# A change to a kernel

A Trainium2 kernel in raw Bass. Each change is traced through the code before it is run; then its result is given, and at the end why.

## The inputs

From the reference program:

~~~python
D_MODEL = 1024
BATCH = 1
SEQ = 512
DEPTH = 1
NSA_HEADS = 8
NSA_KV_GROUPS = 2
NSA_HEAD_DIM = 64
CMP_LEN = 32
CMP_STRIDE = 16
CMP_HIDDEN = 128
SLC_LEN = 64
N_SELECT = 16
WINDOW = 512
Q_BLOCK = 128
FORCE_SCORE = 1e4
HGRN_HEADS = 4
HGRN_KEY_DIM = 128
HGRN_VAL_DIM = 128
HGRN_CHUNK = 64
D_FF = -(-8 * D_MODEL // (3 * 256)) * 256
RMS_EPS = 1e-6
NSA_WIDTH = NSA_HEADS * NSA_HEAD_DIM
NSA_KV_WIDTH = NSA_KV_GROUPS * NSA_HEAD_DIM
HGRN_KEY_WIDTH = HGRN_HEADS * HGRN_KEY_DIM
HGRN_VAL_WIDTH = HGRN_HEADS * HGRN_VAL_DIM
MIX_WIDTH = NSA_WIDTH + HGRN_VAL_WIDTH
IN_SIZES = (NSA_WIDTH,) + (NSA_KV_WIDTH,) * 6 + (3 * NSA_HEADS, HGRN_KEY_WIDTH, HGRN_KEY_WIDTH, HGRN_VAL_WIDTH, HGRN_VAL_WIDTH)
IN_WIDTH = sum(IN_SIZES)
DEPTH_2 = 2
CHUNK = 64
EPS = 1e-6
ROPE_THETA = 10000.0
SB_HEAD_DIM = 64
SB_WIDTH = D_MODEL // 2
SB_HEADS = SB_WIDTH // SB_HEAD_DIM
DF_HEAD_DIM = 64
DF_WIDTH = D_MODEL - SB_WIDTH
DF_HEADS = DF_WIDTH // (2 * DF_HEAD_DIM)
D_FF_2 = 4 * D_MODEL
def setup_inputs(seed=0):
    out = dict(first_inputs(seed))
    for name, value in second_inputs(seed + 1).items():
        if name != "x":
            out[name + "_2"] = value
    return out
def setup_inputs(seed=0):
    import zlib
    import numpy as np
    out = dict(_drawn_inputs(seed))
    spreads = {}
    factors = {'norm_mix': 3.627,
     'q_norm': 8.0,
     'k_norm': 8.0,
     'hgrn_o_norm': 6.555,
     'norm_ffn': 3.841,
     'attn_norm_2': 5.419,
     'subln_norm_2': 64.0,
     'lam_q2_2': 29.674,
     'mlp_norm_2': 11.608,
     'final_norm_2': 8.019,
     'lam_q1_2': 4.921,
     'lam_k1_2': 5.487}
    for name, (base, spread) in spreads.items():
        noise = np.random.default_rng([zlib.crc32(name.encode()), seed]).standard_normal(out[name].shape)
        drawn = base * np.exp(spread * noise) if base else spread * noise
        out[name] = jnp.asarray(drawn.astype(out[name].dtype))
    for name, factor in factors.items():
        out[name] = (out[name] * factor).astype(out[name].dtype)
    return out
~~~

## The kernel

This version passes the check below. Parts that the changes do not touch are left out, as marked.

~~~python
from contextlib import ExitStack
import numpy as np
import concourse.bass as bass
from concourse import mybir
F32 = mybir.dt.float32
F32R = mybir.dt.float32r
BF16 = mybir.dt.bfloat16
U32 = mybir.dt.uint32
ALU = mybir.AluOpType
ACT = mybir.ActivationFunctionType
AX = mybir.AxisListType
P = 128
D = 1024
T = 512
KC = D // P
NB = T // P
FF1 = 2816
FF2 = 4096
EPS = 1e-6
NEG = -1e30
RING = 4
LO_PARTS = 4
RAW = 3
CONST_W = [("ident", 128), ("o1024", 128), ("cols", 8), ("ones", 128), ("bd64", 128), ("o128", 128),
           ("m_sb", 128), ("m_causal", 128), ("m_chunk", 128), ("cmp_add", 128),
           ("cmp_mul", 128), ("restart", 512), ("lev", 768), ("cos", 512), ("sin", 512)]
CONST_AT = {}
# ... lines 28 to 31 left out
CW = _at
EARLY = CONST_AT["ones"][0]
LATE = CONST_AT["cos"][0]
R_NM, R_NF, R_AN, R_FN, R_MN, R_LB = 0, 8, 16, 32, 40, 56
R_ON, R_SL, R_QN, R_KN, R_LQ, R_LK, R_PK, R_PV, NROWS = 64, 65, 67, 68, 71, 73, 75, 91, 107
C_Q, C_KC, C_VC, C_KS, C_VS, C_KW, C_VW, C_G = 0, 512, 640, 768, 896, 1024, 1152, 1280
C_HQ, C_HF, C_HI, C_HG = 1304, 1816, 2328, 2840
LEVELS = (32, 16, 8, 4, 2, 1)
LAMBDA_INIT = (0.8 - 0.6 * float(np.exp(-0.3 * 0)), 0.8 - 0.6 * float(np.exp(-0.3 * 1)))
def shape_constants():
    c = np.zeros((P, CW), np.float32)
    def put(name, a):
        at, w = CONST_AT[name]
        c[:, at:at + w] = np.asarray(a, np.float32).reshape(P, w)
# ... lines 46 to 61 left out
    for a, m in enumerate(LEVELS):
        s, q = i[:, None], i[None, :]
        lev[:, a] = (s // (2 * m) == q // (2 * m)) & (s % (2 * m) < m) & (q % (2 * m) >= m)
    put("lev", lev)
    inv = (np.float32(1.0) / (np.float32(10000.0) ** (np.arange(0, 64, 2, dtype=np.float32) / np.float32(64)))).astype(np.float32)
    ang = (np.arange(T, dtype=np.float32)[None, :] * inv[(i % 32), None]).astype(np.float32)
    put("cos", np.cos(ang))
    put("sin", np.sin(ang) * np.where(i % 64 < 32, -1.0, 1.0)[:, None].astype(np.float32))
    cols = np.zeros((P, 8))
    cols[:, 0] = EPS
    put("cols", cols)
    return c
EVENTS = {
    "setup": dict(M_fill=1, M_dve=1), "setup2": dict(M_fill=1, M_dve=1),
    "params1": dict(prm=1), "params2": dict(M_fill=1, M_act=1), "first": dict(),
    "xin": dict(S_fill=1, S_act=1, xh=1, xl=1), "xsq": dict(x_sq=1), "xdiag": dict(x_diag=1), "split": dict(), "split2": dict(), "loads": dict(), "cmpc": dict(cmp_c=1),
    "prep": dict(sq=1, xh=1, xl=1),
    "norm": dict(M_fill=1, M_act=1, rstd=1),
    "mmA": dict(), "mmB": dict(unit=1), "mmK": dict(),
    "resid": dict(acc=1),
    "evc": dict(acc=1, cmp_t=1),
    "cmp1": dict(M_fill=1, M_dve=1, g_in=1, g_e=1, g_ok=1),
    "cmp2k": dict(M_fill=1, M_dve=1, sq=1),
    "cmp3k": dict(M_fill=1, M_act=1, nq_r=1, kc_ok=1),
    "cmp2v": dict(M_fill=1, M_dve=1),
    "nq": dict(acc=1, sq=1), "nq2": dict(M_fill=1, M_act=1, nq_r=1, nq_ok=1),
    "vt": dict(acc=1), "vt2": dict(M_fill=1, M_dve=1),
    "ga": dict(acc=1, ga_x=1, ga_ok=1), "ga2": dict(M_fill=1, M_dve=1, g_ok2=1),
    "ca1": dict(S_fill=1, S_dve=1, c_x=1, c_e=1), "ca2": dict(c_ok=1),
    "cb": dict(S_fill=1, S_act=1, S_dve=1),
    "cv": dict(pv=1),
# ... lines 93 to 114 left out
def events_of(item):
    kind = item[0]
    if kind == "mmK":
        return dict(unit=1) if item[2] == KC - 1 else {}
    if kind == "mmP":
        return dict(unit=1) if item[4] == len(item[1]["ks"]) else {}
    if kind == "d3" and item[1] == 3:
        return dict(S_fill=1, S_act=1)
    return EVENTS[kind]
def marks_of(item):
    kind = item[0]
    if kind == "resid":
        return dict(xt_ok="acc")
    if kind == "mixo":
        return dict(mixed="ul")
# ... lines 130 to 132 left out
        return dict(p_scaled="n_ok")
# ... lines 134 to 138 left out
        return dict(pt1_read="pv")
# ... lines 140 to 146 left out
        return dict(s4="pv")
# ... lines 148 to 156 left out
        return dict(at_read="O_fill", o_sq="O_act")
    if kind == "on1":
        return dict(on_oy="o_y")
    if kind == "on2":
        return dict(oy_read="ul")
    if kind == "rope":
        return dict(rope_ok="rp")
    if kind == "sbk":
        return dict(sbk_ok="acc")
# ... lines 166 to 168 left out
        return dict(hk_ok="M_dve", hd_read="M_fill")
    if kind == "cb":
        return dict(pct_a="S_act", pct_d="S_dve")
    if kind == "fg3":
        return dict(hb_ok="si_ok")
# ... lines 174 to 176 left out
        return dict(T0_free="T_dve")
# ... lines 178 to 184 left out
        return dict(hu="T_fill")
    if kind == "hu2":
        return dict(T0_free="T_dve", T1_free="T_dve")
    if kind == "hn1":
        return dict(T0_free="T_dve", oy="o_y")
    if kind == "ca2":
        return dict(cmp_ok="c_ok")
# ... lines 192 to 200 left out
def mm(unit):
    return [("mmA", unit), ("mmB", unit)]
def unit(w, col, x, ks=tuple(range(8)), first=False, **kw):
    return dict(w=w, col=col, x=x, ks=tuple(ks), first=first, **kw)
def produced(items):
    return tuple(it[-1] for it in items if it[0] in ("mixo", "on2", "hn2"))
ORDER = [
# ... lines 208 to 247 left out
def periods(order, last):
    out = [(kind, t + ahead, *rest) for t in range(-1, 5) for kind, ahead, *rest in order if 0 <= t + ahead < 4]
    return [it for it in out if it not in last] + last
def with_early(attn, units):
    out = []
    for n, it in enumerate(attn):
        if it[0] == "early":
            _, a, lo = it
            it = ("mmP", dict(units[a], early=len(produced(attn[n:]))), a, lo, lo + 1)
        out.append(it)
    return out
def rest_of(units, c, attn):
    began = len({it[2] for it in attn if it[0] == "mmP"})
    done = max([it[4] for it in attn if it[0] == "mmP" and it[2] == c], default=0)
    return ([("mmP", dict(units[c], more=c + 2 < began), 0, done, KC)] if done else mm(units[c])) + \
        [("resid", c, units[c]["bank"] if done else 0)]
X, SQ, HI = (lambda c: ("x", c)), (lambda h: ("xsq", h)), (lambda n: ("split", n))
MM = lambda n, *ks: [("m", n, k) for k in ks]
HEAD = [X(0), X(1), HI(0), X(2), SQ(0), HI(1), *MM(0, 0, 1), X(3), *MM(0, 2), X(4), *MM(1, 0, 1), SQ(1), X(5),
        *MM(1, 2), *MM(0, 3), *MM(1, 3), X(6), *MM(0, 4), *MM(1, 4), X(7), ("split2", 2), *MM(0, 5), *MM(1, 5), ("xdiag",), ("split2", 3),
        *MM(0, 6), *MM(1, 6), ("norm",), *MM(0, 7), *MM(1, 7)]
LO_HEAD = [(0, 0), (0, 1), (1, 0), (1, 1), (0, 2), (1, 2), (0, 3), (1, 3)]
def block1():
    s = []
    def u(col, **kw):
        return unit("w_in", col, "h", **kw)
    pair = (u(C_KC), u(C_VC))
    s += [("setup",), ("first", pair)]
    for step in HEAD:
        if step[0] == "x":
            s.append(("xin", step[1], ("vec", R_NM + step[1])))
        elif step[0] == "m":
            s.append(("mmK", pair, step[2], step[1]))
        else:
            s.append(step)
    s += [("evc", 0), ("evc", 1), ("setup2",)]
    s += [("mmA", u(C_KS)), ("mmB", u(C_KS)), ("nq", 4)]
    s += [("mmA", u(C_VS)), ("loads",), ("nq2", 4, R_KN + 1), ("mmB", u(C_VS)), ("vt",)]
    s += [("mmA", u(C_KW)), ("cmpc",), ("cmp1", 0), ("mmB", u(C_KW)), ("vt2", "vs"), ("nq", 5)]
    s += [("mmA", u(C_VW)), ("nq2", 5, R_KN + 2), ("cmp2k",), ("mmB", u(C_VW)), ("vt",)]
    s += [("mmA", u(C_G)), ("cmp3k",), ("params1",), ("cmp1", 1), ("mmB", u(C_G)), ("vt2", "vw"), ("ga",)]
    cols = {"hi": C_HI, "hg": C_HG, "hf": C_HF, "hq": C_HQ}
    attn = []
    for kind, i, *rest in periods(ORDER, LAST1):
        if kind in ("mmA", "mmB"):
            attn.append((kind, u(C_Q, pair=i) if rest[0] == "q" else u(cols[rest[0]] + 128 * i)))
        elif kind == "hn2":
            attn.append(("hn2", i, 4 + i))
        elif kind == "nq2":
            attn.append(("nq2", i, R_QN))
        elif kind in ("silu", "silu2"):
            attn.append((kind, rest[0], i))
        elif kind in ("vt", "vt2"):
            attn.append((kind, *rest))
        else:
            attn.append((kind, i, *rest))
    attn[8:8] = [("ga2",)]
    attn[4:4] = [("cmp2v",)]
    attn[1:1] = [("params2",)]
    order = produced(attn)
    w_out = [unit("w_out", 128 * c, "u", order, first=(c < 4), mixrows=True, bank=c) for c in range(KC)]
    attn = with_early(attn, w_out)
    s += attn
    for c in range(KC):
        s += rest_of(w_out, c, attn) + [("prep", c, ("vec", R_NF + c))]
    def ffn_round(nc_, r, last):
        out = []
        for c in range(nc_):
            out += mm(unit("w_gate_up", 1024 * r + 128 * c, "h", first=(c == 0 and r == 0)))
            out += ([("norm",)] if c == 0 and r == 0 else []) + [("gate",)]
            out += mm(unit("w_gate_up", FF1 + 1024 * r + 128 * c, "h")) + [("up", c)]
        for c in range(KC):
            out += mm(unit("w_down", 128 * c, "u", range(nc_), first=(c == 0), k0=8 * r))
            out += [("resid", c)]
            if last:
                out.append(("prep", c, ("vec", R_AN + c)))
        return out
    s += [("rotary",)] + ffn_round(8, 0, False) + ffn_round(8, 1, False) + ffn_round(6, 2, True)
    return s
def units_of(items):
    return sum(events_of(it).get("unit", 0) for it in items)
def block2(layer, behind=0):
    s = [("lay",)]
    def u(col, **kw):
        return unit("w_in_2", col, "h", k0=8 * layer, **kw)
# ... lines 333 to 335 left out
        if kind in ("mmA", "mmB"):
# ... lines 337 to 342 left out
        elif kind in ("vt", "vt2", "dfr", "rope"):
# ... lines 344 to 352 left out
    def ffn_round(r, last):
        out = []
        for c in range(8):
            out += mm(unit("w_ff1_2", 1024 * r + 128 * c, "h", first=(c == 0 and r == 0), k0=8 * layer))
            out += ([("norm",)] if c == 0 and r == 0 else []) + [("relu", c)]
        for c in range(KC):
            out += mm(unit("w_ff2_2", 128 * c, "u", first=(c == 0), k0=32 * layer + 8 * r)) + [("resid", c)]
            if last:
                out.append(("prep", c, ("cur", c)))
        return out
# ... lines 363 to 367 left out
    def down(n):
        return unit("w_ff2_2", P * ((last + n) % RING if n < RING else n), "u", k0=32 * layer + 24)
# ... lines 370 to 381 left out
def whole():
    s = block1() + block2(0)
    return s + block2(1, units_of(s))
class Walk:
    def __init__(self, eng, me):
        self.e, self.me = eng, me
        self.base, self.own = {}, 0
    def at(self, key, k=0):
        return self.base.get(key, 0) + k
    def begun(self, key, k=0):
        return self.at(key, k) > 0
    def chained(self):
        self.own += 1
        return self.at(self.me, self.own)
    def over(self, item):
        for name, n in events_of(item).items():
            self.base[name] = self.base.get(name, 0) + n
        for name, key in marks_of(item).items():
            self.base[name] = self.base[key]
        self.base[self.me] = self.base.get(self.me, 0) + self.own
        self.own = 0
def walk(w, items, stage):
    for item in items:
        stage(w, item)
        w.over(item)
SEMS = ["act", "dve", "unit", "whi", "wlo", "acc", "land0", "land1", "land2", "swap",
# ... lines 408 to 412 left out
LANDED = 96
def build(nc, dram, out):
    sched = whole()
    with ExitStack() as ctx:
        def sb(name, shape, dt=F32):
            return ctx.enter_context(nc.sbuf_tensor(name, shape, dt))
        def pb(name, shape):
            return ctx.enter_context(nc.psum_tensor(name, shape, F32))
        sems = {n: ctx.enter_context(nc.semaphore("s_" + n)) for n in SEMS}
# ... lines 422 to 428 left out
        cst = sb("cst", [P, CW])
# ... lines 430 to 434 left out
        W = sb("W", [P, 12832])
        accs, S, TT = pb("accs", [P, 2, T]), pb("S", [P, 2, T]), pb("TT", [P, 2, T])
        O, M = pb("O", [P, T]), pb("M", [P, T])
        def con(name):
            at, w = CONST_AT[name]
            return cst[:, at:at + w]
        def cut(at, n):
            return W[:, at:at + n]
        def cut3(at, a, b):
            return W[:, at:at + a * b].rearrange("p (a b) -> p a b", b=b)
# ... lines 445 to 456 left out
        xin = cut3(0, NB, D)
        sq2 = (sq[:, :], vT[:, :])
        q4 = cut3(0, 4, T)
        kts = [cut(3072, T), cut(3584, T)]
        vs = {"vs": cut3(4096, NB, P), "vw": cut3(4608, NB, P)}
        PTb, pct = [cut3(1024, 2, T), cut3(2048, 2, T)], cut3(2048, 2, T)
        HD, HK, HS, HQD = cut3(5120, 2, T), cut3(7680, NB, P), cut3(8192, 7, P), cut(9088, T)
        HA = cst[:, LATE:LATE + T].rearrange("p (b n) -> p b n", n=P)
# ... lines 465 to 470 left out
        kc2 = [cut3(9600, 3, T), cut3(11136, 3, T)]
# ... lines 472 to 480 left out
        L_AT, R_AT, WT_AT, AT_AT = (6144, 5120), 4096, 6912, 10240
# ... lines 482 to 488 left out
        tsum = small[:, 94:102]
        ssc, scb, scr = nsm[:, 0:8], nsm[:, 8:12], nsm[:, 12:16]
        def pt_view(at, qb):
            return W[:, at + P * qb:at + P * qb + 384 * (qb + 1)].rearrange("p (k c) -> p k c", c=384)[:, :, 0:P]
        def wt_view(qb):
            v = W[:, WT_AT + P * qb:WT_AT + P * qb + P]
            return bass.AP(v.tensor, v.offset, [list(v.ap[0]), [1664, 2], [384, qb + 1], [1, P]])
        def backwards(t):
            return bass.AP(t.tensor, t.offset + t.shape[-1] - 1, [list(t.ap[0]), [-1, t.shape[-1]]])
        def pt_rows(at, kb):
            return W[:, at + 512 * kb:at + 512 * kb + T - P * kb]
        def hrows(g):
            return slice(64 * g, 64 * g + 64)
        def sides(left, right, m):
            step = right.offset - left.offset
            return bass.AP(left.tensor, left.offset, [list(left.ap[0]), [2 * m, T // (2 * m)], [step + m, 2], [1, m]])
        def gates_of(i, s):
            return G24.rearrange("p b (g h s) -> p b g h s", g=2, s=3)[:, :, :, i, s]
        def rsq(n):
            return q4[:, 1] if n >= 4 else vT[:, :]
# ... lines 509 to 535 left out
            def load_x(n):
                c = slice(256 * n, 256 * n + 256)
                x4 = dram["x"].rearrange("a (b p) d -> p (a b) d", p=P)
                sp.dma_start(xin[:, :, c], x4[:, :, c]).then_inc(sems[f"ld_x{n}"], 16)
# ... lines 540 to 570 left out
                    sp.wait_ge(sems["S_fill"], at("S_fill"))
# ... lines 572 to 586 left out
        def _(pool):
            w = Walk(pool, "pool")
            at, begun, chained = w.at, w.begun, w.chained
            def part_lo(ahead, n):
                unit_no = w.base.get("unit", 0) + ahead
                slot, ks = unit_no % RING, slice(KC // LO_PARTS * n, KC // LO_PARTS * (n + 1))
                hi, lo = (XhW[:, ahead - RING], XlW[:, ahead - RING]) if ahead >= RING else (whi[:, slot], wlo[:, slot])
                pool.tensor_tensor(lo[:, ks], raw[:, unit_no % RAW, ks], hi[:, ks].bitcast(F32), ALU.subtract).then_inc(sems["wlo"], 1)
            def split_lo(ahead):
                pool.wait_ge(sems["whi"], at("unit", ahead + 1))
                if begun("unit", ahead + 1 - RING):
                    pool.wait_ge(sems["unit"], at("unit", min(0, ahead + 1 - RING)))
                for n in range(LO_PARTS):
                    part_lo(ahead, n)
# ... lines 601 to 618 left out
        def _(act):
            w = Walk(act, "act")
            at, begun, chained = w.at, w.begun, w.chained
            A = act.activation
            def split_hi(ahead, late=False):
                n = w.base.get("unit", 0) + ahead
                slot = n % RING
                if begun("unit", ahead + 1 - RING):
                    act.wait_ge(sems["unit"], at("unit", min(0, ahead + 1 - RING) if late else ahead + 1 - RING))
                act.wait_ge(sems[f"land{n % RAW}"], LANDED * (n // RAW + 1))
                A(XhW[:, ahead - RING] if ahead >= RING and late else whi[:, slot], raw[:, n % RAW], ACT.Copy).then_inc(sems["whi"], 1)
            def gain(where):
                kind, n = where
                return vec[:, n:n + 1] if kind == "vec" else cur[:, n:n + 1]
            def stage(w, item):
                kind = item[0]
                if kind == "setup":
# ... lines 636 to 645 left out
                    for h in range(2):
                        c = slice(64 * h, 64 * h + 64)
                        act.dma_start(rows[R_QN:R_QN + 1, c], dram["q_norm"]).then_inc(v, 16)
                        act.dma_start(rows[R_KN:R_KN + 3, c], dram["k_norm"][0]).then_inc(v, 16)
                elif kind == "xin":
                    _, c, g = item
                    act.wait_ge(sems["S_fill"], at("S_fill", 1))
                    A(xT[:, c], S[:, c % 2, :], ACT.Copy).then_inc(sems["S_act"], 1)
                    act.wait_ge(sems["S_act"], at("S_act", 1))
                    act.wait_ge(sems["M_dve"], 1)
                    A(Xh[:, c], xT[:, c], ACT.Copy, scale=gain(g)).then_inc(sems["xh"], 1)
                    act.wait_ge(sems["xh"], at("xh", 1))
                elif kind == "split":
                    split_hi(item[1])
                elif kind == "params1":
                    act.wait_ge(sems["prm"], at("prm", 1))
                    A(t4b, t4b, ACT.Exp).then_inc(sems["act"], 1)
                    act.wait_ge(sems["act"], chained())
                    A(t4c, t4c, ACT.Exp).then_inc(sems["act"], 1)
                    act.wait_ge(sems["act"], chained())
                elif kind == "params2":
                    act.wait_ge(sems["M_fill"], at("M_fill", 1))
                    A(le, M[:, 0:4], ACT.Exp).then_inc(sems["M_act"], 1)
                    act.wait_ge(sems["M_act"], at("M_act", 1))
                elif kind == "mmA":
                    split_hi(2)
                elif kind == "mmP":
                    if item[3] == 0 and item[2] < 2:
                        split_hi(2 + item[2])
                    elif item[4] == KC and item[1]["more"]:
                        split_hi(4)
                elif kind == "split2":
                    split_hi(item[1])
                elif kind == "prep":
                    _, c, g = item
                    if begun("acc"):
                        act.wait_ge(sems["acc"], at("acc"))
                    act.wait_ge(sems["S_dve"], at("S_dve"))
                    if begun("xl"):
                        act.wait_ge(sems["xl"], at("xl"))
                    A(sq[:, :], xT[:, c], ACT.Square).then_inc(sems["sq"], 1)
                    act.wait_ge(sems["sq"], at("sq", 1))
                    A(Xh[:, c], xT[:, c], ACT.Copy, scale=gain(g)).then_inc(sems["xh"], 1)
                    act.wait_ge(sems["xh"], at("xh", 1))
                elif kind == "norm":
                    act.wait_ge(sems["M_fill"], at("M_fill", 1))
                    if begun("acc"):
                        act.wait_ge(sems["acc"], at("acc"))
                    act.wait_ge(sems["xl"], at("xl"))
                    A(rstd[:, :], M[:, :], ACT.Ln, bias=eps).then_inc(sems["M_act"], 1)
                    act.wait_ge(sems["M_act"], at("M_act", 1))
                    A(rstd[:, :], rstd[:, :], ACT.Exp, scale=-0.5).then_inc(sems["rstd"], 1)
                    act.wait_ge(sems["rstd"], at("rstd", 1))
                elif kind == "evc":
                    n = item[1]
                    t, v = q4[:, 3 - n], sems[f"cmp_dma{n}"]
                    act.wait_ge(sems["cmp_t"], at("cmp_t", 1))
                    act.dma_start(kc2[n][64:128, 0, 0:T - 1], t[0:64, 1:T]).then_inc(v, 16)
                    act.dma_start(kc2[n][0:64, 1, :], t[64:128, :]).then_inc(v, 16)
                elif kind == "cmp1":
                    act.wait_ge(sems["g_in"], at("g_in", 1))
# ... lines 707 to 728 left out
                elif kind == "nq":
                    n = item[1]
                    act.wait_ge(sems["acc"], at("acc", 1))
                    act.wait_ge(sems["xl"], at("xl"))
                    act.wait_ge(sems["M_fill"], at("M_fill"))
                    A(sq[:, :], (q4[:, n % 2] if n < 4 else kts[n - 4]), ACT.Square).then_inc(sems["sq"], 1)
# ... lines 735 to 750 left out
                    act.wait_ge(sems["S_fill"], at("S_fill", 1))
                    if begun("pt1_read"):
                        act.wait_ge(sems["pv"], at("pt1_read"))
                    A(pct[0:31, 0], S[0:31, 0, :], ACT.Copy).then_inc(sems["S_act"], 1)
                    act.wait_ge(sems["S_act"], at("S_act", 1))
                elif kind == "n1":
# ... lines 757 to 760 left out
                        act.wait_ge(sems["S_fill"], at(f"P{qb}_free"))
                    for g in range(2):
                        A(probs[qb][:, g, 0:n], S[:, g, 0:n], ACT.Exp, bias=nmx[:, c + g:c + g + 1], accum_out=sme[:, c + g:c + g + 1]).then_inc(sems["S_act" if g else "act"], 1)
                        act.wait_ge(sems["S_act" if g else "act"], at("S_act", 1) if g else chained())
                elif kind == "n3":
                    _, i, a, kb = item
                    n = T - P * kb
                    act.wait_ge(sems["S_fill"], at("S_fill", 1))
                    if begun(f"pt{kb % 2}_read"):
                        act.wait_ge(sems["pv"], at(f"pt{kb % 2}_read"))
                    A(PTb[kb % 2][:, :, 0:n], S[:, :, 0:n], ACT.Copy).then_inc(sems["S_act"], 1)
                    act.wait_ge(sems["S_act"], at("S_act", 1))
# ... lines 773 to 830 left out
                    act.wait_ge(sems["xl"], at("xl"))
# ... lines 832 to 866 left out
                elif kind == "s1":
                    qb = item[2]
                    L = cut3(L_AT[qb % 2], 2, P * (qb + 1))
                    act.wait_ge(sems["S_fill"], at("S_fill", 1))
                    if begun(f"L{qb % 2}_free"):
                        act.wait_ge(sems["T_fill"], at(f"L{qb % 2}_free"))
                    A(L, S[:, :, 0:P * (qb + 1)], ACT.Abs).then_inc(sems["S_act"], 1)
                    act.wait_ge(sems["S_act"], at("S_act", 1))
# ... lines 875 to 878 left out
                elif kind == "s2":
                    L = cut3(L_AT[item[2] % 2], 2, P * (item[2] + 1))
# ... lines 881 to 897 left out
                        act.wait_ge(sems["S_fill"], at(f"dpS{p}_free"))
# ... lines 899 to 914 left out
                    act.wait_ge(sems["S_fill"], at("S_fill", 1))
                    A(nat[:, :, P * c:P * c + P], S[:, c % 2, :].rearrange("p (b n) -> p b n", n=P), ACT.Copy).then_inc(sems["S_act"], 1)
                    act.wait_ge(sems["S_act"], at("S_act", 1))
                elif kind == "grp":
                    _, b, h = item
                    act.wait_ge(sems["acc"], at("acc", 1))
                    A(sq[:, :], nat[:, b, T * h:T * h + T], ACT.Square, accum_out=ssc[:, 2 * b + h:2 * b + h + 1]).then_inc(sems["sq"], 1)
                    act.wait_ge(sems["sq"], at("sq", 1))
                elif kind == "fin":
# ... lines 924 to 933 left out
        def _(dve):
# ... lines 935 to 937 left out
            def acc():
                return accs[:, (w.base["unit"] - 1) % 2]
            def gain(where):
                kind, n = where
                return vec[:, n:n + 1] if kind == "vec" else cur[:, n:n + 1]
            def scaled(dst, back=0):
                dve.wait_ge(sems["unit"], at("unit", -back))
                dve.wait_ge(sems["rstd"], at("rstd"))
                TTn(dst, accs[:, (w.base["unit"] - 1 - back) % 2], rstd[:, :], ALU.mult).then_inc(sems["acc"], 1)
                dve.wait_ge(sems["acc"], at("acc", 1))
            def limited(dst, src):
                TS(dst, src, -44.0, None, ALU.max).then_inc(sems["si_x"], 1)
                dve.wait_ge(sems["si_x"], at("si_x", 1))
            def layer_gains(l):
                CP(nxt[:, 0:8], vec[:, R_MN + 8 * l:R_MN + 8 * l + 8]).then_inc(sems["dve"], 1)
                dve.wait_ge(sems["dve"], chained())
                CP(nxt[:, 8:9], sublg[:, l:l + 1]).then_inc(sems["dve"], 1)
                dve.wait_ge(sems["dve"], chained())
                CP(nxt[:, 9:10], nlam[:, l:l + 1]).then_inc(sems["dve"], 1)
                dve.wait_ge(sems["dve"], chained())
            def stage(w, item):
                kind = item[0]
                if kind == "setup":
                    for n in range(2):
                        dve.memset(kc2[n][:, 2, :], 0.0).then_inc(sems["dve"], 1)
                        dve.wait_ge(sems["dve"], chained())
                    dve.memset(lp, 0.0).then_inc(sems["dve"], 1)
# ... lines 965 to 972 left out
                elif kind == "params1":
                    dve.wait_ge(sems["ld_const2"], 16)
                    for n, name in enumerate(("ident", "m_sb", "m_causal", "m_chunk")):
                        CP(masks[:, n, :], con(name)).then_inc(sems["dve"], 1)
# ... lines 977 to 1003 left out
                        TS(nlam[:, l:l + 1], nlam[:, l:l + 1], -LAMBDA_INIT[l], None, ALU.add).then_inc(sems["dve"], 1)
                        dve.wait_ge(sems["dve"], chained())
                        TS(sublg[:, l:l + 1], vec[:, R_SL + l:R_SL + l + 1], 1.0 - LAMBDA_INIT[l], None, ALU.mult).then_inc(sems["dve"], 1)
                        dve.wait_ge(sems["dve"], chained())
                    layer_gains(0)
                elif kind == "cmpc":
                    CP(kc2[0][:, 2, 0:32:2], vec[:, R_PK:R_PV]).then_inc(sems["dve"], 1)
                    dve.wait_ge(sems["dve"], chained())
                    CP(kc2[1][:, 2, 0:32:2], vec[:, R_PV:NROWS]).then_inc(sems["cmp_c"], 1)
                    dve.wait_ge(sems["cmp_c"], at("cmp_c", 1))
                elif kind == "xin":
                    _, c, g = item
                    dve.wait_ge(sems["xh"], at("xh", 1))
                    STT(Xl[:, c], xT[:, c], gain(g), Xh[:, c].bitcast(F32), ALU.mult, ALU.subtract).then_inc(sems["xl"], 1)
                elif kind == "xsq":
                    h = item[1]
                    for n in (2 * h, 2 * h + 1):
                        dve.wait_ge(sems[f"ld_x{n}"], 16)
                    for b in range(NB):
                        half = xin[:, b, T * h:T * h + T]
                        STT(sq2[h], half, 1.0, half, ALU.mult, ALU.mult, accum_out=tsum[:, NB * h + b:NB * h + b + 1]).then_inc(sems["x_sq"] if b == NB - 1 else sems["dve"], 1)
                        dve.wait_ge(sems["x_sq"] if b == NB - 1 else sems["dve"], at("x_sq", 1) if b == NB - 1 else chained())
                elif kind == "xdiag":
                    TTn(tsum[:, 0:NB], tsum[:, 0:NB], tsum[:, NB:2 * NB], ALU.add).then_inc(sems["dve"], 1)
                    dve.wait_ge(sems["dve"], chained())
                    for b in range(NB):
                        TS(ssq[:, P * b:P * b + P], ident, tsum[:, b:b + 1], None, ALU.mult).then_inc(sems["x_diag"] if b == NB - 1 else sems["dve"], 1)
                        dve.wait_ge(sems["x_diag"] if b == NB - 1 else sems["dve"], at("x_diag", 1) if b == NB - 1 else chained())
                elif kind == "prep":
                    _, c, g = item
                    dve.wait_ge(sems["M_fill"], at("M_fill"))
                    dve.wait_ge(sems["sq"], at("sq", 1))
                    if c == 0:
                        CP(ssq[:, :], sq[:, :]).then_inc(sems["dve"], 1)
                        dve.wait_ge(sems["dve"], chained())
                    else:
                        TTn(ssq[:, :], ssq[:, :], sq[:, :], ALU.add).then_inc(sems["dve"], 1)
                        dve.wait_ge(sems["dve"], chained())
                    dve.wait_ge(sems["xh"], at("xh", 1))
                    STT(Xl[:, c], xT[:, c], gain(g), Xh[:, c].bitcast(F32), ALU.mult, ALU.subtract).then_inc(sems["xl"], 1)
                elif kind == "resid":
                    c = item[1]
# ... lines 1046 to 1049 left out
                elif kind == "evc":
                    n = item[1]
                    t = q4[:, 3 - n]
                    scaled(t, 1 - n)
                    CP(kc2[n][0:64, 0, :], t[0:64]).then_inc(sems["dve"], 1)
                    dve.wait_ge(sems["dve"], chained())
                    CP(kc2[n][64:128, 1, 0:T - 1], t[64:128, 1:T]).then_inc(sems["cmp_t"], 1)
                    dve.wait_ge(sems["cmp_t"], at("cmp_t", 1))
                elif kind == "cmp1":
# ... lines 1059 to 1086 left out
                elif kind == "cmp3k":
                    dve.wait_ge(sems["nq_r"], at("nq_r", 1))
                    STT(kcT, kcT, vec[:, R_KN:R_KN + 1], kcr, ALU.mult, ALU.mult).then_inc(sems["kc_ok"], 1)
                    dve.wait_ge(sems["kc_ok"], at("kc_ok", 1))
                elif kind == "cmp2v":
# ... lines 1092 to 1097 left out
                elif kind == "nq2":
                    _, n, g = item
                    t = q4[:, n % 2] if n < 4 else kts[n - 4]
                    dve.wait_ge(sems["nq_r"], at("nq_r", 1))
                    STT(t, t, vec[:, g:g + 1], rsq(n), ALU.mult, ALU.mult).then_inc(sems["nq_ok"], 1)
                    dve.wait_ge(sems["nq_ok"], at("nq_ok", 1))
                elif kind == "vt":
                    scaled(vT[:, :])
                elif kind == "vt2":
# ... lines 1107 to 1109 left out
                    if item[1] == "dfv" and begun("at_read"):
                        dve.wait_ge(sems["O_fill"], at("at_read"))
                    CP(vs[item[1]], M[:, :].rearrange("p (b n) -> p b n", n=P)).then_inc(sems["M_dve"], 1)
                    dve.wait_ge(sems["M_dve"], at("M_dve", 1))
                elif kind == "ga":
# ... lines 1115 to 1122 left out
                    dve.wait_ge(sems["S_fill"], at("S_fill", 1))
# ... lines 1124 to 1149 left out
                    dve.wait_ge(sems["S_fill"], at("S_fill", 1))
# ... lines 1151 to 1157 left out
                    dve.wait_ge(sems["S_fill"], at("S_fill", 1))
# ... lines 1159 to 1163 left out
                    dve.wait_ge(sems["S_act"], at(f"n1_{h}"))
# ... lines 1165 to 1242 left out
                elif kind == "hF":
# ... lines 1244 to 1246 left out
                    F = HD[:, a % 2].rearrange("p (n h t) -> p n h t", h=2, t=m)
# ... lines 1248 to 1292 left out
                elif kind == "relu":
                    scaled(tg)
                    STT(tu, tg, 0.0, tg, ALU.max, ALU.mult).then_inc(sems["u_new"], 1)
                    dve.wait_ge(sems["u_new"], at("u_new", 1))
                    dve.wait_ge(sems["uh"], at("uh", 1))
                    TTn(Ul[:, item[1]], tu, Uh[:, item[1]].bitcast(F32), ALU.subtract).then_inc(sems["ul"], 1)
                    dve.wait_ge(sems["ul"], at("ul", 1))
                elif kind == "lay":
                    dve.wait_ge(sems["xl"], at("xl"))
                    CP(cur[:, 0:8], vec[:, R_AN + 8:R_AN + 16]).then_inc(sems["dve"], 1)
                    dve.wait_ge(sems["dve"], chained())
# ... lines 1304 to 1306 left out
                elif kind == "sbq":
                    dve.wait_ge(sems["unit"], at("unit"))
                    if begun("s1_read"):
                        dve.wait_ge(sems["S_fill"], at("s1_read"))
                    dve.wait_ge(sems["rstd"], at("rstd"))
                    STT(sbq, acc(), 0.125, rstd[:, :], ALU.mult, ALU.mult).then_inc(sems["acc"], 1)
                    dve.wait_ge(sems["acc"], at("acc", 1))
                elif kind == "sbk":
                    scaled(sbk)
                elif kind == "dfr":
                    if item[1] == 0:
                        dve.wait_ge(sems["unit"], at("unit"))
                        dve.wait_ge(sems["rstd"], at("rstd"))
                        STT(rt, acc(), 0.125, rstd[:, :], ALU.mult, ALU.mult).then_inc(sems["acc"], 1)
                        dve.wait_ge(sems["acc"], at("acc", 1))
                    else:
# ... lines 1323 to 1336 left out
                    dve.wait_ge(sems["S_act"], at("S_act", 1))
                    TS(cut3(R_AT, 2, n), S[:, :, 0:n], 0.0, None, ALU.max).then_inc(sems["dve"], 1)
                    dve.wait_ge(sems["dve"], chained())
                elif kind == "s2":
                    qb = item[2]
                    n = P * (qb + 1)
                    L, R = cut3(L_AT[qb % 2], 2, n), cut3(R_AT, 2, n)
# ... lines 1344 to 1350 left out
                elif kind == "d1":
                    n = P * (item[2] + 1)
                    dve.wait_ge(sems["T_fill"], at("T_fill", 1))
                    dve.tensor_reduce(nm[item[2] % 2], TT[:, :, 0:n], AX.X, ALU.max, negate=True).then_inc(sems["T_dve"], 1)
                    dve.wait_ge(sems["T_dve"], at("T_dve", 1))
                elif kind == "d2":
# ... lines 1357 to 1363 left out
                    dve.wait_ge(sems["dve"], chained())
                    STT(dps[p][:, 0, 0:n], dps[p][:, 1, 0:n], c1[p], dps[p][:, 0, 0:n], ALU.mult, ALU.add).then_inc(sems["p_ok"], 1)
                    dve.wait_ge(sems["p_ok"], at("p_ok", 1))
                elif kind == "grp":
# ... lines 1368 to 1372 left out
                    dve.wait_ge(sems["S_act"], at("S_act"))
# ... lines 1374 to 1377 left out
                elif kind == "fin":
                    b = item[1]
                    dve.wait_ge(sems["ld_gain"], 16)
                    dve.wait_ge(sems["fin_r"], at("fin_r", 1))
                    STT(ob[:, b, T:D], nat[:, b, T:D], scr[:, b:b + 1], gainT[:, T:D], ALU.mult, ALU.mult).then_inc(sems["y1"], 1)
            walk(w, sched, stage)
        @block.tensor
        def _(pe):
# ... lines 1386 to 1388 left out
            def transposes(dst, src, blocks, n=P):
                for b in range(blocks):
                    last = pe.transpose(dst[0:n, P * b:P * b + P], src[:, b, 0:n], ident)
                return last
            def stage(w, item):
                kind = item[0]
                if kind == "setup":
                    pe.wait_ge(sems["ld_const"], 16)
                    pe.wait_ge(sems["ld_mix"], 16)
                    pe.transpose(M[:, 0:8], rows[0:8, :], ident[0:8, 0:8]).then_inc(sems["M_fill"], 1)
                elif kind == "setup2":
                    pe.wait_ge(sems["ld_vec"], 17 * 16)
                    pe.wait_ge(sems["M_act"], at("M_act"))
                    pe.transpose(M[:, 0:NROWS], rows[0:NROWS, :], ident[0:NROWS, 0:NROWS]).then_inc(sems["M_fill"], 1)
                elif kind == "params2":
                    pe.wait_ge(sems["ld_const2"], 16)
                    pe.wait_ge(sems["M_act"], at("M_act"))
                    pe.wait_ge(sems["M_dve"], at("M_dve"))
                    pe.wait_ge(sems["prm"], at("prm"))
                    mmul(M[:, 0:4], ones, lp, start=True, stop=True).then_inc(sems["M_fill"], 1)
                elif kind == "xin":
                    c = item[1]
                    pe.wait_ge(sems[f"ld_x{c // 2}"], 16)
                    if begun("S_act", -1):
                        pe.wait_ge(sems["S_act"], at("S_act", -1))
                    for b in range(NB):
                        last = pe.transpose(S[:, c % 2, P * b:P * b + P], xin[:, b, P * c:P * c + P], ident)
                    last.then_inc(sems["S_fill"], 1)
                elif kind == "norm":
                    pe.wait_ge(sems["xl"], at("xl"))
                    pe.wait_ge(sems["x_diag"], 1)
                    if begun("M_act"):
                        pe.wait_ge(sems["M_act"], at("M_act"))
                    pe.wait_ge(sems["M_dve"], at("M_dve"))
                    mmul(M[:, :], o1024, ssq[:, :], start=True, stop=True).then_inc(sems["M_fill"], 1)
                elif kind in ("mmA", "mmB"):
                    u = item[1]
                    n = w.base.get("unit", 0)
                    slot, ks = n % RING, u["ks"]
                    half = (len(ks) + 1) // 2
                    pe.wait_ge(sems["wlo"], LO_PARTS * at("unit", 1) - (LO_PARTS - max(ks[:half]) * LO_PARTS // KC - 1 if kind == "mmA" else 0))
                    if kind == "mmA":
                        pe.wait_ge(sems["whi"], at("unit", 1))
# ... lines 1432 to 1434 left out
                    for i, k in enumerate(ks):
                        if (i < half) != (kind == "mmA"):
                            continue
                        if u["first"]:
                            pe.wait_ge(sems[ready], at(ready, i + 1 - len(ks) + u.get("early", 0)))
                        y = accs[:, n % 2]
                        mmul(y, whi[:, slot, k], xh[:, k], start=(i == 0), stop=False)
# ... lines 1442 to 1445 left out
                elif kind == "mmP":
# ... lines 1447 to 1458 left out
                    for i in range(lo, hi):
                        k = ks[i]
                        if u["first"]:
                            pe.wait_ge(sems["ul"], at("ul", i + 1 - len(ks) + u.get("early", 0)))
                        mmul(y, whi[:, slot, k], Uh[:, k], start=(i == 0), stop=False)
                        mmul(y, whi[:, slot, k], Ul[:, k], start=False, stop=False)
# ... lines 1465 to 1467 left out
                elif kind == "mmK":
                    _, units, k, n = item
                    y = accs[:, n]
                    pe.wait_ge(sems["whi"], n + 1)
                    pe.wait_ge(sems["xl"], k + 1)
                    mmul(y, whi[:, n, k], Xh[:, k], start=(k == 0), stop=False)
                    mmul(y, whi[:, n, k], Xl[:, k], start=False, stop=False)
# ... lines 1475 to 1478 left out
                elif kind == "cmp1":
# ... lines 1480 to 1483 left out
                    pe.wait_ge(sems[f"cmp_dma{n}"], 32)
                    pe.wait_ge(sems["cmp_c"], at("cmp_c"))
                    pe.wait_ge(sems["ld_cmp"], 64)
                    for a in range(16):
# ... lines 1488 to 1494 left out
                        last = mmul(M[64 * g:64 * g + 64, 0:31], w2[0], gl[:, 31 * g:31 * g + 31], start=True, stop=True)
                    last.then_inc(sems["M_fill"], 1)
                elif kind == "cmp3k":
                    pe.wait_ge(sems["sq"], at("sq"))
                    pe.wait_ge(sems["M_act"], at("M_act"))
                    pe.wait_ge(sems["M_dve"], at("M_dve"))
                    mmul(M[:, 0:32], bd64, kcs, start=True, stop=True).then_inc(sems["M_fill"], 1)
                elif kind == "cmp2v":
                    pe.wait_ge(sems["g_ok"], at("g_ok"))
                    pe.wait_ge(sems["M_act"], at("M_act"))
                    pe.wait_ge(sems["M_dve"], at("M_dve"))
                    for g in range(2):
                        last = mmul(M[0:31, 64 * g:64 * g + 64], gl[:, 31 * g:31 * g + 31], w2[1], start=True, stop=True)
                    last.then_inc(sems["M_fill"], 1)
                elif kind == "nq2":
                    pe.wait_ge(sems["sq"], at("sq_q"))
                    pe.wait_ge(sems["M_act"], at("M_act"))
                    pe.wait_ge(sems["M_dve"], at("M_dve"))
                    mmul(M[:, :], bd64, sq[:, :], start=True, stop=True).then_inc(sems["M_fill"], 1)
                elif kind in ("vt2", "ga2"):
                    pe.wait_ge(sems["acc"], at("acc"))
                    if begun("ga_ok"):
                        pe.wait_ge(sems["ga_ok"], at("ga_ok"))
                    pe.wait_ge(sems["M_act"], at("M_act"))
                    pe.wait_ge(sems["M_dve"], at("M_dve"))
                    src = (vT[:, :] if kind == "vt2" else gq).rearrange("p (b n) -> p b n", n=P)
                    transposes(M, src, NB).then_inc(sems["M_fill"], 1)
                elif kind == "ca1":
                    i = item[1]
                    pe.wait_ge(sems["nq_ok"], at(f"q{i}"))
                    pe.wait_ge(sems["kc_ok"], at("kc_ok"))
                    pe.wait_ge(sems["S_act"], at("S_act"))
# ... lines 1527 to 1531 left out
                    last.then_inc(sems["S_fill"], 1)
                elif kind == "cb":
                    pe.wait_ge(sems["c_ok"], at("cmp_ok"))
                    pe.wait_ge(sems["S_act"], at("S_act"))
# ... lines 1536 to 1538 left out
                    last.then_inc(sems["S_fill"], 1)
                elif kind == "cv":
                    pe.wait_ge(sems["S_act"], at("pct_a"))
# ... lines 1542 to 1552 left out
                    pe.wait_ge(sems["S_act"], at("S_act"))
# ... lines 1554 to 1558 left out
                    last.then_inc(sems["S_fill"], 1)
# ... lines 1560 to 1562 left out
                    pe.wait_ge(sems["S_act"], at("S_act"))
# ... lines 1564 to 1567 left out
                    last.then_inc(sems["S_fill"], 1)
                elif kind == "n4":
                    _, i, a, kb = item
                    pe.wait_ge(sems["S_act"], at(f"pt{kb % 2}"))
# ... lines 1572 to 1601 left out
                elif kind == "hF":
# ... lines 1603 to 1605 left out
                    F = HD[:, a % 2]
# ... lines 1607 to 1618 left out
                elif kind == "hn1":
                    pe.wait_ge(sems["T_act"], at("sq_o"))
                    pe.wait_ge(sems["M_act"], at("M_act"))
                    pe.wait_ge(sems["M_dve"], at("M_dve"))
                    mmul(M[:, :], o128, sq[:, :], start=True, stop=True).then_inc(sems["M_fill"], 1)
                elif kind == "on1":
                    pe.wait_ge(sems["O_act"], at("o_sq"))
# ... lines 1626 to 1632 left out
                    pe.wait_ge(sems["S_act"], at("S_act"))
# ... lines 1634 to 1638 left out
                    last.then_inc(sems["S_fill"], 1)
# ... lines 1640 to 1673 left out
                        pe.wait_ge(sems["S_act"], at("S_act"))
# ... lines 1675 to 1679 left out
                    turned.then_inc(sems["S_fill" if item[1] == 3 else "T_fill"], 1)
# ... lines 1681 to 1683 left out
                        pe.wait_ge(sems["S_act"], at("at_okS"))
# ... lines 1685 to 1694 left out
                    pe.wait_ge(sems["S_act"], at("S_act", -1) if c else at("S_act"))
                    pe.wait_ge(sems["S_dve"], at("S_dve"))
                    transposes(S[:, c % 2], xT[:, c].rearrange("p (b n) -> p b n", n=P), NB).then_inc(sems["S_fill"], 1)
# ... lines 1698 to 1716 left out
_INS = ["x", "norm_mix", "w_in", "q_norm", "k_norm", "cmp_pos_k", "cmp_pos_v", "cmp_k_w1", "cmp_k_w2", "cmp_v_w1",
# ... lines 1718 to 1720 left out
def kernel(**inputs):
# ... lines 1722 to 1726 left out
    dram = {name: nc.dram_tensor(f"in_{name}_dram", a.shape, mybir.dt.from_np(a.dtype), kind="ExternalInput").ap()
            for name, a in arrays.items()}
    out = nc.dram_tensor("out_0_dram", (1, T, D), F32, kind="ExternalOutput").ap()
# ... lines 1730 to 1734 left out
~~~

## The check

Each version is built for the chip and then run in the instruction-level simulator with its race detector on. The run must end, and the outputs must be finite and agree with the reference within bounds. A version can fail by a data race, a semaphore race, a deadlock, NaN or inf, wrong values, a read of memory that it has not written, or a refusal by the build. The simulator fills memory that was never written with NaN and refuses most reads of bytes that still belong to an earlier tile. The race detector takes semaphore waits and drains, with what follows from them, as order. Queue order serves between TensorE's matmuls and transposes, except in the row-tile case below; on another engine it does not order a compute instruction's write after an earlier compute instruction's read, whatever the distance. It also counts as data races, when nothing orders them, two engines on one PSUM bank and 32-partition quadrant, reads included; two matmuls from different row tiles of one tiling mode into one bank and quadrant; and two Pool instructions in which different Q7 cores both read or both write the same 16 partitions, the cores being counted from each operand's start partition. A wait on an engine's compute instruction covers its earlier compute instructions. Most reads of SBUF or PSUM bytes last written under another tensor's name are refused, padding included.

## Change 1, to the kernel above

~~~diff
--- before.py
+++ after.py
@@ -74,7 +74,7 @@
 EVENTS = {
     "setup": dict(M_fill=1, M_dve=1), "setup2": dict(M_fill=1, M_dve=1),
     "params1": dict(prm=1), "params2": dict(M_fill=1, M_act=1), "first": dict(),
-    "xin": dict(S_fill=1, S_act=1, xh=1, xl=1), "xsq": dict(x_sq=1), "xdiag": dict(x_diag=1), "split": dict(), "split2": dict(), "loads": dict(), "cmpc": dict(cmp_c=1),
+    "xin": dict(S_fill=1, S_act=1, xh=1, xl=1), "xsq": dict(), "xdiag": dict(x_diag=1), "warm": dict(), "split": dict(), "loads": dict(), "cmpc": dict(cmp_c=1),
     "prep": dict(sq=1, xh=1, xl=1),
     "norm": dict(M_fill=1, M_act=1, rstd=1),
     "mmA": dict(), "mmB": dict(unit=1), "mmK": dict(),
@@ -261,18 +261,18 @@
     done = max([it[4] for it in attn if it[0] == "mmP" and it[2] == c], default=0)
     return ([("mmP", dict(units[c], more=c + 2 < began), 0, done, KC)] if done else mm(units[c])) + \
         [("resid", c, units[c]["bank"] if done else 0)]
-X, SQ, HI = (lambda c: ("x", c)), (lambda h: ("xsq", h)), (lambda n: ("split", n))
-MM = lambda n, *ks: [("m", n, k) for k in ks]
-HEAD = [X(0), X(1), HI(0), X(2), SQ(0), HI(1), *MM(0, 0, 1), X(3), *MM(0, 2), X(4), *MM(1, 0, 1), SQ(1), X(5),
-        *MM(1, 2), *MM(0, 3), *MM(1, 3), X(6), *MM(0, 4), *MM(1, 4), X(7), ("split2", 2), *MM(0, 5), *MM(1, 5), ("xdiag",), ("split2", 3),
-        *MM(0, 6), *MM(1, 6), ("norm",), *MM(0, 7), *MM(1, 7)]
+X, SQ, HI = (lambda c: ("x", c)), (lambda b, h: ("xsq", b, h)), (lambda n: ("split", n))
+MM, WARM = (lambda n, k: ("m", n, k)), (lambda n: ("warm", n))
+HEAD = [SQ(0, 0), X(0), X(1), WARM(2), HI(0), SQ(1, 0), X(2), SQ(2, 0), X(3), WARM(5), HI(1), SQ(3, 0),
+        MM(0, 0), X(4), MM(0, 1), SQ(0, 1), MM(0, 2), X(5), MM(1, 0), MM(1, 1), MM(1, 2), SQ(1, 1), MM(0, 3), X(6), MM(1, 3),
+        SQ(2, 1), SQ(3, 1), ("xdiag",), MM(0, 4), X(7), MM(1, 4), HI(2), MM(0, 5), MM(1, 5), HI(3), MM(0, 6), MM(1, 6), ("norm",), MM(0, 7), MM(1, 7)]
 LO_HEAD = [(0, 0), (0, 1), (1, 0), (1, 1), (0, 2), (1, 2), (0, 3), (1, 3)]
 def block1():
     s = []
     def u(col, **kw):
         return unit("w_in", col, "h", **kw)
     pair = (u(C_KC), u(C_VC))
-    s += [("setup",), ("first", pair)]
+    s += [("warm", 4), ("setup",), ("first", pair), ("warm", 4)]
     for step in HEAD:
         if step[0] == "x":
             s.append(("xin", step[1], ("vec", R_NM + step[1])))
@@ -282,8 +282,8 @@
             s.append(step)
     s += [("evc", 0), ("evc", 1), ("setup2",)]
     s += [("mmA", u(C_KS)), ("mmB", u(C_KS)), ("nq", 4)]
-    s += [("mmA", u(C_VS)), ("loads",), ("nq2", 4, R_KN + 1), ("mmB", u(C_VS)), ("vt",)]
-    s += [("mmA", u(C_KW)), ("cmpc",), ("cmp1", 0), ("mmB", u(C_KW)), ("vt2", "vs"), ("nq", 5)]
+    s += [("mmA", u(C_VS)), ("nq2", 4, R_KN + 1), ("mmB", u(C_VS)), ("vt",)]
+    s += [("mmA", u(C_KW)), ("loads",), ("cmpc",), ("cmp1", 0), ("mmB", u(C_KW)), ("vt2", "vs"), ("nq", 5)]
     s += [("mmA", u(C_VW)), ("nq2", 5, R_KN + 2), ("cmp2k",), ("mmB", u(C_VW)), ("vt",)]
     s += [("mmA", u(C_G)), ("cmp3k",), ("params1",), ("cmp1", 1), ("mmB", u(C_G)), ("vt2", "vw"), ("ga",)]
     cols = {"hi": C_HI, "hg": C_HG, "hf": C_HF, "hq": C_HQ}
@@ -674,8 +674,6 @@
                         split_hi(2 + item[2])
                     elif item[4] == KC and item[1]["more"]:
                         split_hi(4)
-                elif kind == "split2":
-                    split_hi(item[1])
                 elif kind == "prep":
                     _, c, g = item
                     if begun("acc"):
@@ -1016,13 +1014,12 @@
                     dve.wait_ge(sems["xh"], at("xh", 1))
                     STT(Xl[:, c], xT[:, c], gain(g), Xh[:, c].bitcast(F32), ALU.mult, ALU.subtract).then_inc(sems["xl"], 1)
                 elif kind == "xsq":
-                    h = item[1]
+                    _, b, h = item
                     for n in (2 * h, 2 * h + 1):
                         dve.wait_ge(sems[f"ld_x{n}"], 16)
-                    for b in range(NB):
-                        half = xin[:, b, T * h:T * h + T]
-                        STT(sq2[h], half, 1.0, half, ALU.mult, ALU.mult, accum_out=tsum[:, NB * h + b:NB * h + b + 1]).then_inc(sems["x_sq"] if b == NB - 1 else sems["dve"], 1)
-                        dve.wait_ge(sems["x_sq"] if b == NB - 1 else sems["dve"], at("x_sq", 1) if b == NB - 1 else chained())
+                    half = xin[:, b, T * h:T * h + T]
+                    STT(sq2[h], half, 1.0, half, ALU.mult, ALU.mult, accum_out=tsum[:, NB * h + b:NB * h + b + 1]).then_inc(sems["dve"], 1)
+                    dve.wait_ge(sems["dve"], chained())
                 elif kind == "xdiag":
                     TTn(tsum[:, 0:NB], tsum[:, 0:NB], tsum[:, NB:2 * NB], ALU.add).then_inc(sems["dve"], 1)
                     dve.wait_ge(sems["dve"], chained())
@@ -1406,6 +1403,11 @@
                     pe.wait_ge(sems["M_dve"], at("M_dve"))
                     pe.wait_ge(sems["prm"], at("prm"))
                     mmul(M[:, 0:4], ones, lp, start=True, stop=True).then_inc(sems["M_fill"], 1)
+                elif kind == "warm":
+                    pe.wait_ge(sems["dve"], 1)
+                    zero = kc2[0][:, 2, 0:P]
+                    for _ in range(item[1]):
+                        mmul(O[:, 0:P], zero, zero, start=True, stop=True)
                 elif kind == "xin":
                     c = item[1]
                     pe.wait_ge(sems[f"ld_x{c // 2}"], 16)
@@ -1507,6 +1509,7 @@
                         last = mmul(M[0:31, 64 * g:64 * g + 64], gl[:, 31 * g:31 * g + 31], w2[1], start=True, stop=True)
                     last.then_inc(sems["M_fill"], 1)
                 elif kind == "nq2":
+                    pe.wait_ge(sems["ld_const2"], 16)
                     pe.wait_ge(sems["sq"], at("sq_q"))
                     pe.wait_ge(sems["M_act"], at("M_act"))
                     pe.wait_ge(sems["M_dve"], at("M_dve"))
~~~

### Trace

1. Hunks in order.
- EVENTS: `xsq` no longer counts `x_sq`; `warm` is added with no events; `split2` goes.
- HEAD: `SQ(b, h)` is one block per item. `WARM` items appear, and units 2 and 3 use `("split", n)`. `("xdiag",)` and the mmK items move.
- block1: `("warm", 4)` stands before and after `setup`/`first`; `("loads",)` moves from after mmA(C_VS) to after mmA(C_KW).
- ACT: the `split2` branch goes.
- DVE: `xsq` does one STT and counts it on `dve`.
- PE: the `warm` branch does zero matmuls into `O[:, 0:P]`; `nq2` gains a wait on `ld_const2`.

2. Does the first warm read written bytes? `zero = kc2[0][:, 2, 0:P]`, and `kc2[0]` is `cut3(9600, 3, T)`, so the operand is W columns 10624 to 10751. DVE setup starts with `dve.memset(kc2[n][:, 2, :], 0.0).then_inc(sems["dve"], 1)` for n=0, covering 10624 to 11135 on all partitions. PE has `pe.wait_ge(sems["dve"], 1)`, which that increment meets. DVE has nothing to do for the warm item, so it reaches setup without PE. This closes without a cycle.

3. Is the matmul legal? Both operands are [128, 128] float32 views in SBUF, and the output is 128 fp32 columns, 512 bytes in the 2 KiB bank O. The Trainium skill's PSUM page limits one matmul to 512 fp32 in a bank. Start and stop are both set, so nothing stale is summed. The values are zero, so no NaN enters.

4. Who later writes `zero`? `cmpc` does, with `CP(kc2[0][:, 2, 0:32:2], ...)` on DVE. Before it DVE has passed `scaled(t, 1 - n)` in evc, which waits on `unit` at 1 and then 2. Those increments come from mmK matmuls issued after every warm, and a wait on an engine's compute instruction covers its earlier compute instructions. The write is ordered after the reads.

5. Does O collide? Warm matmuls run only in setup and early HEAD. The known users of O are attention items much later. A later TensorE write to O has queue order behind the warms, and a later reader waits on such a write. `start=True` on a warm clears bits in O's bank alone. M, S and accs are other banks, so groups open in accs keep theirs. Warm itself is finished before MM(0, 0) in HEAD.

6. Do the counters stay aligned? `over` calls `events_of`; `EVENTS["warm"]` is an empty dict, so no base moves. Old xsq: three `dve` increments and one `x_sq` per half. New: one `dve` increment per item, eight items. Each is followed by `dve.wait_ge(sems["dve"], chained())`; `own` becomes 1 and is folded into `base["dve"]` by `over`. For SQ(0, 0) after setup with base D the wait is D+1; SQ(3, 1) is the eighth such increment. No printed wait uses `x_sq`; PE norm uses `x_diag` at 1.

7. Are all tsum columns ready at xdiag? The column is `NB * h + b`: (0,0)→0, (1,0)→1, (2,0)→2, (3,0)→3, (0,1)→4, (1,1)→5, (2,1)→6, (3,1)→7. HEAD places all eight before `("xdiag",)`, each awaited by DVE. The scratch `sq2[h]` is rewritten four times per half, always after a wait. For h=0 the loads waited for are ld_x0 and ld_x1, covering columns 0 to 511; for h=1, ld_x2 and ld_x3. The sum of squares is complete.

8. Does the head deadlock? PE X(0) needs ld_x0. ACT waits S_fill≥1 and M_dve≥1, the latter from DVE setup before SQ(0, 0). DVE X(0) waits xh≥1. PE X(2) waits S_act≥1 and X(3) waits S_act≥2; no PE xin waits on DVE. MM(0, 0) waits whi≥1 and xl≥1; X(0), HI(0) and also HI(1) precede it. MM(1, 2) needs whi≥2 and xl≥3; X(2) precedes it. MM(0, 3) needs xl≥4 and X(3) is earlier. MM(1, 6) needs xl≥7 after X(6). Norm has base xl=8 after X(7). MM(0, 7) and MM(1, 7) need xl≥8. The last two still raise unit in order 0, 1. No backward dependency appears.

9. Does every k appear once for each unit? Unit 0: 0, 1, 2, 3, 4, 5, 6, 7. Unit 1: 0, 1, 2, 3, 4, 5, 6, 7. `start=(k == 0)` comes first and k=7 last. Interleaved groups use `accs[:, n]`, 512 fp32 each, thus separate banks.

10. Are units 2 and 3 still split? ACT's `split` branch calls `split_hi(item[1])`, exactly as the removed branch did. At HI(2) the unit base is 0, so n=2, slot 2, `land2`≥96; HI(3) gives n=3, slot 3, `land0`≥192. `begun("unit", 0)` is false at ahead=3. Order 0, 1, 2, 3 is kept, so whi counts 1 to 4 keep their meaning. The low halves come from Pool, whose stage is left out, and SP's is partly left out. A key on `split2` there would stop `wlo` short of 16, but no printed line shows one. This remains open.

11. Does moving `loads` starve a reader? cmp1 0 on PE waits `ld_cmp`≥64 and stands after loads in the list. The new `ld_const2` wait in nq2 4 stands before loads. Were the DMA issued in loads, and SP held at mmA(C_KW) by a raw slot that ACT must free while ACT waits M_fill in nq2, this would hang. The issuing line is left out. In the old order, however, PE's printed waits at nq2 (`sq`, `M_act`, `M_dve`) name producers from before loads, yet it reads bd64. That does not show where the DMA is issued. The added wait only strengthens order.

12. Do overwrites of xin hold? evc writes `q4[:, 3 - n]`, W columns 1536 to 2047 for n=0. The preceding unit wait covers PE's transposes, and DVE's own squares were all awaited. This closes.

13. Weighing: all printed counts, banks and orders hold. The riskiest new access is PE's read of `kc2[0][:, 2, 0:P]` in the first warm, closed by `pe.wait_ge(sems["dve"], 1)` on the memset. The residual risk is a hang from an unseen Pool or SP line. The forecast is a pass.

Verdict before the run: it passes the check (chance of passing: 71 in 100).

### Result

The version passed the check.

## Why change 1 passed

A near version failed with a data race:

~~~text
RaceCondition: Single-core race (core 0)
READ(cst) without proper synchronization with prior op WRITE(cst) that updates s_ld_const2 to 16, but this READ only waited on s_ld_const2 >= 0. The prior op is SDMA packets on HWDGE queue of SP (qSPDynamicHW) engines 0,1,2,3,4,5,6,7,8,9,10,11,12,13,14,15 (#16 on engine 0).
Prior Instruction I-72 :  SP DMACopy out=[dt.float32@cst_set+264:[[3592, 128], [1, 2304]]] in=[dt.float32@in_consts_dram_set+264:[[3592, 128], [1, 2304]]] queue=qSPDynamicHW mode=Copy oob_is_err=True cce_op=AluOpType.bypass single_packet=False ant_dge_precooked=True  update:S[s_ld_const2]+=16
[cut]
~~~

From that version to this one:

~~~diff
--- before.py
+++ after.py
@@ -1510,4 +1510,5 @@
                     last.then_inc(sems["M_fill"], 1)
                 elif kind == "nq2":
+                    pe.wait_ge(sems["ld_const2"], 16)
                     pe.wait_ge(sems["sq"], at("sq_q"))
                     pe.wait_ge(sems["M_act"], at("M_act"))
~~~

The place most easily broken is the first `bd64` matmul in `nq2`. From `CONST_W`, `ones` starts at column 264 and `bd64` covers 392 to 519. The message's DMA I-72 writes 2304 columns from 264, that is 264 to 2567, and reports `s_ld_const2`.

The change moves `("loads",)` from before `("nq2", 4, R_KN + 1)` to after mmA(C_KW). The `loads` stage is left out, so it is only likely that it ordered this read in the passing kernel. The other printed waits of `nq2` are on `sq`, `M_act` and `M_dve`. DVE's printed wait on `ld_const2` stands in `params1`, which comes later.

The near version lacks `pe.wait_ge(sems["ld_const2"], 16)` in `nq2`. Its message says a READ of `cst` "only waited on s_ld_const2 >= 0". The reader is cut from the message; PE's `mmul(M[:, :], bd64, sq[:, :], ...)` is the likely one, since that wait is the only differing line.

The rule comes from the message and from the DMA page: only the full 16 shows that the data has landed. With the wait, this read and PE's later reads in `cmp3k` and `params2` follow the DMA.

On a chip. No chip run of this version is shown, and a pass in the simulator leaves that open.

The trace in hindsight. The forecast was right, though its main risk was misplaced. Step 13 called the warm read of `kc2[0]` the riskiest access. Steps 2 and 4 do close that read, but the near run shows the fragile one is `bd64` in `nq2`. Step 11 reached the moved `loads` and the new wait, yet tested only for a hang and closed with "only strengthens order", without saying that it supplies the order the move likely took away. The issue point rested on left-out lines. The result settles the open doubts of steps 10 and 11: no left-out Pool or SP line made this version hang.

To carry over. When a schedule item with loads or waits is moved past a reader, list which DMA semaphore that reader's engine has waited on by then, and check that it covers the columns read.
